# A change to a kernel

A Trainium2 kernel in raw Bass. Each change is traced through the code before it is run; then its result is given, and at the end why.

## The inputs

From the reference program:

~~~python
D_MODEL = 1024
BATCH = 1
SEQ = 512
DEPTH = 1
CHUNK = 64
MEM_LEN = 256
Q_BLOCK = 128
EPS = 1e-6
RET_HEADS = 4
RET_DK = D_MODEL // RET_HEADS
RET_DV = 2 * RET_DK
RET_THETA_BASE = 10000.0
DIFF_HEADS = 8
DIFF_DK = D_MODEL // (2 * DIFF_HEADS)
DIFF_DV = 2 * DIFF_DK
ROPE_THETA = 500000.0
ROT_DIM = DIFF_DK // 4
LAMBDA_INIT_SCALE = 0.1
MEM_HEADS = 4
MEM_DH = D_MODEL // MEM_HEADS
D_FF = 2816
N_BRANCHES = 3
RET_QK_W = RET_HEADS * RET_DK
RET_V_W = RET_HEADS * RET_DV
DIFF_QK_W = DIFF_HEADS * 2 * DIFF_DK
DIFF_V_W = DIFF_HEADS * DIFF_DV
MEM_Q_W = MEM_HEADS * MEM_DH
GATE_W = N_BRANCHES * D_MODEL
IN_SPLITS = (RET_QK_W, RET_QK_W, RET_V_W, RET_V_W, DIFF_QK_W, DIFF_QK_W, DIFF_V_W, MEM_Q_W, GATE_W)
D_IN = int(sum(IN_SPLITS))
IN_OFFSETS = tuple(int(o) for o in np.cumsum(IN_SPLITS)[:-1])
DEPTH_2 = 2
A_HEADS = 4
A_DK = 128
A_DV = 128
CONV_K = 4
B_HEADS = 4
B_DK = 128
B_DV = 128
C_HEADS = 16
C_KV_HEADS = 4
C_GROUP = C_HEADS // C_KV_HEADS
C_HD = 64
def setup_inputs(seed=0):
    out = dict(first_inputs(seed))
    for name, value in second_inputs(seed + 1).items():
        if name != "x":
            out[name + "_2"] = value
    return out
def setup_inputs(seed=0):
    import zlib
    import numpy as np
    out = dict(_drawn_inputs(seed))
    spreads = {}
    factors = {'b_gate': 8.0,
     'mem_norm': 8.0,
     'mem_q_norm': 8.0,
     'mem_k_norm': 8.0,
     'i_bias_b_2': 200.0,
     'diff_q_norm': 7.387,
     'diff_k_norm': 8.0,
     'diff_lambda_q1': 6.206,
     'diff_lambda_k1': 8.0,
     'diff_lambda_q2': 6.114,
     'diff_lambda_k2': 8.0,
     'diff_subln': 6.778,
     'ffn2_norm': 7.231,
     'sinks_c_2': 2.765}
    for name, (base, spread) in spreads.items():
        noise = np.random.default_rng([zlib.crc32(name.encode()), seed]).standard_normal(out[name].shape)
        drawn = base * np.exp(spread * noise) if base else spread * noise
        out[name] = __import__('jax').numpy.asarray(drawn.astype(out[name].dtype))
    for name, factor in factors.items():
        out[name] = (out[name] * factor).astype(out[name].dtype)
    return out
~~~

## The kernel

This version passes the check below. Parts that the changes do not touch are left out, as marked.

~~~python
from contextlib import ExitStack
import math
import numpy as np
import concourse.bass as bass
from concourse import mybir
F32 = mybir.dt.float32
F32R = mybir.dt.float32r
I32 = mybir.dt.int32
ALU = mybir.AluOpType
ACT = mybir.ActivationFunctionType
AX = mybir.AxisListType.X
T = 512
D = 1024
EPS = 1e-6
PT = 4
RR = 4
RS = 6
NTMP = 7
AHEAD = 1
NSLOT = 20
NSM = 640
LAM_INIT = 0.8 - 0.6 * math.exp(-0.3 * 0)
C_ID, C_ONE, C_TRI, C_SWD, C_SWC, C_MD, C_BAND, C_B2, C_INV, C_LV = 0, 128, 256, 384, 512, 640, 768, 1024, 1026, 1032
NCST = C_LV + 7 * 128
def constants():
# ... lines 26 to 48 left out
    c[:, C_INV + 2] = np.tile(cinv, 4)
# ... lines 50 to 63 left out
def _cols(a, n):
    return np.ascontiguousarray(np.asarray(a).reshape(n, 128).T)
def _rep(a, n):
    return np.broadcast_to(np.asarray(a).reshape(1, n), (128, n))
QORDER = [(8 * p + j, 8 * p + 4 + j) for p in range(2) for j in range(4)]
LAMS = ("diff_lambda_q1", "diff_lambda_k1", "diff_lambda_q2", "diff_lambda_k2")
def _bq(i):
    b = np.asarray(i["b_qkv_c_2"]).reshape(-1)
    out = np.zeros((128, 10), np.float32)
    for t, (a, c) in enumerate(QORDER):
        out[0:64, t] = b[64 * a:64 * a + 64]
        out[64:128, t] = b[64 * c:64 * c + 64]
    out[:, 8] = b[1024:1152]
    out[:, 9] = b[1152:1280]
    return out
VEC = [
# ... lines 80 to 84 left out
    ("dq", 1, lambda i: np.tile(np.asarray(i["diff_q_norm"]).reshape(64, 1), (2, 1))),
    ("dk", 1, lambda i: np.tile(np.asarray(i["diff_k_norm"]).reshape(64, 1), (2, 1))),
# ... lines 87 to 105 left out
VOFF = {}
NVEC = 0
# ... lines 108 to 110 left out
KNOWN = {}
class Marks:
    def __init__(self, ctx, nc, known):
        self.ctx, self.nc, self.known = ctx, nc, known
        self.sems, self.count, self.value, self.step = {}, {}, {}, 0
    def sem(self, part):
        if part not in self.sems:
            self.sems[part] = self.ctx.enter_context(self.nc.semaphore(part))
        return self.sems[part]
    def up(self, engine, name, *i, by=1):
        part = engine + "_" + name.partition("_")[0]
        self.count[part] = self.count.get(part, 0) + by
        assert (name, *i) not in self.value, (name, *i)
        self.value[name, *i] = part, self.count[part], self.step
        return self.sem(part), by
    def at(self, name, *i):
        if not self.known:
            return self.sem("any"), 1
        part, count, _ = self.known[name, *i]
        return self.sem(part), count
    def step_of(self, name, *i):
        return self.known[name, *i][2] if self.known else 0
WHOLE = ("n1", "nmix", "nff", "nfin", "na", "nr", "nf0", "nc1", "nf1")
GROUPS = [[0, 1]] + [list(range(g, g + 4)) for g in range(2, 22, 4)]
WG, WU, WD = ("ffn1_w_gate", "ffn2_w_gate"), ("ffn1_w_up", "ffn2_w_up"), ("ffn1_w_down", "ffn2_w_down")
O_RQ, O_RK, O_RV, O_RG, O_DQ, O_DK, O_DV, O_MQ, O_G = 0, 1024, 2048, 4096, 6144, 7168, 8192, 9216, 10240
BOFF = 2056
MQS = (0, 1, 4, 2, 3, 5, 6, 7)
SLOT = [dict(q=0, k=1, v=2, T=3, qd=4, L=5, at=6, U=7, X=8), dict(q=9, k=10, v=11, T=12, qd=13, L=14, at=15, U=16, X=17),
# ... lines 140 to 179 left out
        before = f[:2] if f[0][0] == "r_out" else f[:1]
# ... lines 181 to 237 left out
    def ml(h, first=True):
        return ([("m_q", h), ("m_k", h), ("m_og", h)] if first else []) + [
            ("m_w", h), ("m_sc", h, 0), ("m_sc", h, 1), ("m_sc", h, 2), ("m_sc", h, 3), ("m_nd", h), ("m_f", h), ("m_fin", h)]
# ... lines 241 to 253 left out
def plan_mixout(n, w):
    return [("to", n, m) for m in range(8)]
# ... lines 256 to 288 left out
def plan():
    p = plan_ffn(0) + plan_ret() + plan_diff() + plan_mem() + plan_ffn(1) + plan_ab()
    p += [("o_open", "w_out_ab_2", k) for k in (0, 1, 2, 4, 5, 6, 7, 3)] + [("ple", 0, 0)] + [("to", "nab", m) for m in range(8)]
    p += plan_feed(0, "nab", "nf0", "ns0")
    p += plan_swa() + [("ple", 1, 0)] + [("to", "nco", m) for m in range(8)]
    return p + plan_feed(1, "nco", "nf1", "ns1")
# ... lines 295 to 301 left out
        elif kind in ("nqm", "nkm"):
# ... lines 303 to 309 left out
        elif kind in ("r_fac", "d_t1", "m_f"):
# ... lines 311 to 334 left out
PLAN = split(plan())
LATE = {"vector": {}, "scalar": {}, "gpsimd": {}}
def turns(engine):
    place = {s: n + LATE[engine][s] + math.copysign(0.5, LATE[engine][s]) if s in LATE[engine] else n for n, s in enumerate(PLAN)}
    return sorted((p, min(n, math.floor(p)), s) for n, (s, p) in enumerate(place.items()))
MUL, ADD, SUB, MAX, MIN, POW = ALU.mult, ALU.add, ALU.subtract, ALU.max, ALU.min, ALU.pow
TWO_PI_HI, TWO_PI_MID = 6.28125, float(np.float32(0.0019350051879882812))
TURN = (TWO_PI_HI, TWO_PI_MID, float(2 * math.pi - TWO_PI_HI - TWO_PI_MID))
PI_LO = float(np.float32(3.1415925))
MAGIC = 12582912.0
def program(nc, x_in, mem_in, p_in, pos1, pos2, lam_in, vec_in, cst_in, dm_in, wst, out, total, dry=False):
    blocks = []
    with ExitStack() as ctx:
        sb = lambda n, s, d=F32: ctx.enter_context(nc.sbuf_tensor(n, s, d))
        PS = ctx.enter_context(nc.psum_tensor("PS", [128, 8, 512], F32))
        X = sb("X", [128, 8, T])
        HH, HL = sb("HH", [128, 8, T], F32R), sb("HL", [128, 8, T], F32R)
        AH, AL = sb("AH", [128, 8, T], F32R), sb("AL", [128, 8, T], F32R)
        ACC = sb("ACC", [128, 8, T])
        AR = sb("AR", [128, NSLOT, T])
        RAW = sb("RAW", [128, RR, PT * 128])
        WH, WL = sb("WH", [128, RS, PT * 128], F32R), sb("WL", [128, RS, PT * 128], F32R)
        CST = sb("CST", [128, NCST])
        TAB = sb("TAB", [128, 4, T])
        VC = sb("VC", [128, NVEC])
        TMP = sb("TMP", [128, NTMP, T])
        SM = sb("SM", [128, NSM])
        LAM = sb("LAM", [128, 8])
        RBT = sb("RBT", [128, T + 256])
        RB, RBM = RBT[:, 0:T], RBT[:, T:T + 256]
        SC = sb("SC", [128, 16, 16])
        SR = sb("SR", [128, 4, 16])
        Z = sb("Z", [128, 6, 32])
        marks = Marks(ctx, nc, {} if dry else KNOWN)
        at = marks.at
# ... lines 370 to 378 left out
        x, acc, ar, tmp, tab = [(lambda i, a=a: a[:, i, :]) for a in (X, ACC, AR, TMP, TAB)]
        DM = AR[:, 16:20, :].rearrange("p a t -> p (a t)")
# ... lines 381 to 391 left out
        def small(stage, key, n):
            if (stage, key) not in place:
                place[stage, key] = place.get(stage, 0)
                place[stage] = place[stage, key] + n
                assert place[stage] <= NSM, (stage, key)
            a = place[stage, key]
            return SM[:, a:a + n]
        NORM = {"n1": ("a", 1 / D, 8, 4, 1, 1.0), "nmix": ("b", 1 / D, 8, 4, 1, 1.0), "nmem": ("c", 1 / D, 8, 2, 1, 1.0),
# ... lines 400 to 411 left out
        NORM["nkm"] = ("c", 1 / 256, 4, 2, 4, 1.0)
        def last(n):
            return NORM[n][2] - (1 if (n if isinstance(n, str) else n[0]) in WHOLE else 2)
        def nw(n):
            st, _, _, nt, ncol, _ = NORM[n]
            key = n if isinstance(n, str) else (n[0], n[1] % 2)
            return small(st, key, 3 * nt * ncol).rearrange("p (a c) -> p a c", a=3)
        def nwt(n, a):
            return nw(n)[:, a, :].rearrange("p (t c) -> p t c", t=NORM[n][3])
        def nr(n):
            return nwt(n, 2)
        mem_gain = small("c", "mem_gain", 2)
        mem_scale = small("c", "mem_scale", 16).rearrange("p (t c) -> p t c", t=4)
        def eighth(h):
            return small("b", ("d_eighth", h % 2), 8).rearrange("p (t c) -> p t c", t=4)
        def d_stats(h):
            return small("b", ("d_st", h % 2), 32).rearrange("p (t c) -> p t c", t=4)
        def d_once(h):
            return small("b", ("d_once", h % 2), 4).rearrange("p (t c) -> p t c", c=1)
        def q_scale(h):
            return small("e", ("q_scale", h), 4).rearrange("p (t c) -> p t c", c=1)
        def sq(n, k):
            s, a, b = {"na": (0, 1, 2), "nmem": (6, 0, 1), "nf0": (0, 1, 2), "nf1": (0, 1, 2), "nc1": (0, 1, 2)}.get(n, (6, 4, 5))
            return tmp(s if k == 0 else (a, b)[(k - 1) % 2])
        bank_of, last_out, given, turn, lent = {}, [None] * 8, [0] * 8, [0], {}
        started = []
        def lend(label):
            i = min(range(8), key=lambda b: (marks.step_of(*last_out[b]) if last_out[b] else -1, given[b]))
            turn[0] += 1
            given[i] = turn[0]
            before, last_out[i], bank_of[label] = last_out[i], label, i
            return [before] if before else []
        def psum(*label):
            return PS[:, bank_of[label], :]
        def tensor(e):
            def up(name, *i):
                return marks.up("pe", name, *i)
            def bank(*label):
                for mark in lend(label):
                    e.wait_ge(*at(*mark))
                return PS[:, bank_of[label], :]
            def block(name, l, rows, cols):
                i = len(blocks)
                p, c = i // PT, (i % PT) * 128
                blocks.append((name, l, rows, cols))
                if i % PT == 0:
                    e.wait_ge(*at("panel_hi", p))
                return i, WH[:, p % RS, c:c + 128], WL[:, p % RS, c:c + 128]
            def mm(o, l, r, a, z):
                return e.matmul(o, l, r, start=a, stop=z, skip_group_check=True)
            def mm3(o, w, xh, xl, a, z, need_lo=None):
                i, h, lo = w
                first = mm(o, h, xh, a, False)
                if i % PT == 0 and i:
                    first.then_inc(*up("panel_used", i // PT - 1))
                if need_lo:
                    e.wait_ge(*at(*need_lo))
                mm(o, h, xl, False, False)
                if i % PT == 0:
                    e.wait_ge(*at("panel_lo", i // PT))
                return mm(o, lo, xh, False, z)
            def lin(done, label, name, l, cols, ks, opd="H", need=None, n=T, rows=0, rowlist=None):
                o = bank(*label)[:, 0:n]
                hh, ll = (HH, HL) if opd == "H" else (AH, AL)
                for j, k in enumerate(ks):
                    w = block(name, l, rowlist[j] if rowlist else [(rows + 128 * j, 1, 128)], cols)
                    hi, lo = need(k) if need else (None, None)
                    if hi:
                        e.wait_ge(*at(*hi))
                    z = mm3(o, w, hh[:, k, 0:n], ll[:, k, 0:n], j == 0, j == len(ks) - 1, lo)
                z.then_inc(*up("mm", *done))
            def row_of(outs, k, first, last, tiles, opd, need=None, done=None, rowlist=None):
                hh, ll = (HH, HL) if opd == "H" else (AH, AL)
                for j, (o, (name, l, cols)) in enumerate(zip(outs, tiles)):
                    w = block(name, l, rowlist[k] if rowlist else [(128 * k, 1, 128)], cols)
                    hi, lo = need if need and j == 0 else (None, None)
                    if hi:
                        e.wait_ge(*at(*hi))
                    z = mm3(o, w, hh[:, k, :], ll[:, k, :], first, last, lo)
                if done:
                    z.then_inc(*up("mm", *done))
            def tok_row(outs, k, name, l, col, ncol, opd, first, last, done=None):
                hh, ll = (HH, HL) if opd == "H" else (AH, AL)
                ws = [block(name, l, [(128 * k, 1, 128)], [(col + 128 * j, 1, 128)]) for j in range(ncol // 128)]
# ... lines 496 to 510 left out
            def columns(o, col, q, ind, first, nt=4):
                for t in range(nt):
                    z = mm(o[:, 64 * t + col:64 * t + col + ind.shape[1]], quarter(q, t), ind, first and t == 0, True)
                return z
            def turned(label, done, src, n=4):
                o = bank(*label)
                for t in range(n):
                    z = e.transpose(quarter(o, t), src(t), ident)
                z.then_inc(*up("mm", *done))
            def spread(n, label, done, col=0):
                e.wait_ge(*at("factor", n))
                r = nr(n)
                turned(label, done, lambda t: r[:, t, col:col + 1].to_broadcast([128, 128]), NORM[n][3])
# ... lines 524 to 526 left out
            for marks.step, (kind, *i) in enumerate(PLAN):
                started.append(-(-len(blocks) // PT))
                if kind == "fac":
                    n = i[0]
                    K = NORM[n][2]
                    o = bank("factor", n)
                    e.wait_ge(*at("gathered_fin" if n == "nfin" else "gathered", n, last(n)))
                    z = columns(o, 0, sq(n, 0), one1, True, NORM[n][3])
                    if last(n) < K - 1:
                        e.wait_ge(*at("square", n, K - 1))
                        z = columns(o, 0, sq(n, K - 1), one1, False, NORM[n][3])
                    z.then_inc(*up("mm", "fac", n))
                elif kind == "bc":
# ... lines 540 to 934 left out
                elif kind == "to":
                    n, m = i
                    if m > 2 and n == "nab":
                        lin(("to", n, m), ("mix_out", n, m), "w_out_ab_2", 0, cc(128 * m), range(8), "A")
                    elif m > 2:
                        lin(("to", n, m), ("mix_out", n, m), "w_o_c_2", 0, cc(128 * m), range(8), "A", rowlist=SWA_ROWS)
                elif kind == "grow" and i[0] in ("nab", "nco"):
                    n, k = ({"nab": "nf0", "nco": "nf1"}[i[0]], i[1])
                    lent[n, k] = lend(("lo", n, k))
                elif kind == "pf":
                    l, m = i
                    lin(("pf", l, m), ("ple", l, m), "w_ple_2", l, cc(128 * m), range(2), "H",
                        (lambda k: (("ple_hi", l, m // 4, k), ("ple_lo", l, m // 4, k))) if m % 4 == 0 else None)
                elif kind == "u_open":
                    l, k = i
# ... lines 950 to 962 left out
                    l, g, m = i
                    lin(("d", l, g, m), ("ff_acc", l, g, m), "w_down_2", l, cc(128 * m), [4 * (g % 2) + j for j in range(4)], "A",
                        (lambda k: (("u_hi", l, 4 * g + k % 4), ("u_lo", l, 4 * g + k % 4))) if m == 0 else None, rows=512 * g)
                elif kind == "e_open":
                    l, k = i
                    if k == 0:
                        opened[kind] = [bank("ple_gate", l, m) for m in range(4)]
                    row_of(opened[kind], k, k == 0, k == 7, [("w_ple_gate_2", l, cc(128 * m)) for m in range(4)], "A",
                           (("gate_hi", l, k), ("gate_lo", l, k)), ("e", l, 3) if k == 7 else None)
                elif kind == "e":
                    l, m = i
                    if m > 3:
                        lin(("e", l, m), ("ple_gate", l, m), "w_ple_gate_2", l, cc(128 * m), range(8), "A")
                elif kind == "so":
                    k = i[0]
                    if k == 0:
                        opened[kind] = [bank("sq", u) for u in (8, 9, 0)]
                    row_of(opened[kind], k, k == 0, k == 7, [("w_qkv_c_2", 0, SWA_COLS[u]) for u in (8, 9, 0)], "H",
                           (("hi", "nc1", k), ("lo", "nc1", k)), ("sl", 0) if k == 7 else None)
# ... lines 982 to 1025 left out
        SWA_COLS = [[(64 * a, 1, 64), (64 * c, 1, 64)] for a, c in QORDER] + [[(1024, 1, 128)], [(1152, 1, 128)]]
        SWA_ROWS = [[(64 * a, 1, 64), (64 * c, 1, 64)] for a, c in QORDER]
# ... lines 1028 to 1031 left out
        def vector(e):
            def up(name, *i):
                return marks.up("dve", name, *i)
            def tt(o, a, b, op):
                return e.tensor_tensor(o, a, b, op)
            def ts(o, a, s1, s2, op0, op1=None):
                return e.tensor_scalar(o, a, s1, s2, op0, op1) if op1 is not None else e.tensor_scalar(o, a, s1, None, op0)
            def stt(o, a, s, b, op0, op1):
                return e.scalar_tensor_tensor(out=o, in0=a, scalar=s, in1=b, op0=op0, op1=op1)
            def held(n, a):
                _, _, _, nt, nc_, _ = NORM[n]
                return (psum("d_eighth", n[1]) if n[0] == "nd" else psum("factor", n))[:, 0:64 * nt].rearrange("p (t c) -> p t c", t=nt)[:, :, a * nc_:a * nc_ + nc_]
            def variance(n, done=None):
                mult = NORM[n][1]
                e.wait_ge(*at("mm", *(done or ("fac", n))))
                ts(nwt(n, 0), held(n, 0), mult, EPS, MUL, ADD).then_inc(*up("var", n))
                ts(held(n, 1), held(n, 0), mult, EPS, MUL, ADD).then_inc(*up("var_held", n))
            def scaled_variance(n, pre):
                mult = NORM[n][1]
                e.wait_ge(*at("mm", "fac", n))
                stt(held(n, 2), held(n, 0), mult, pre, MUL, MUL).then_inc(*up("var_once", n))
                e.wait_ge(*at("var_once", n))
                tt(held(n, 2), held(n, 2), pre, MUL).then_inc(*up("var_twice", n))
                e.wait_ge(*at("var_twice", n))
                ts(nwt(n, 0), held(n, 2), EPS, None, ADD).then_inc(*up("var", n))
                ts(held(n, 1), held(n, 2), EPS, None, ADD).then_inc(*up("var_held", n))
# ... lines 1058 to 1073 left out
            def low(n, k, src, w):
                e.wait_ge(*at("hi", n, k))
                stt(HL[:, k, :], src, w, f32(HH[:, k, :]), MUL, SUB).then_inc(*up("lo", n, k))
            def gather(n, k):
                e.wait_ge(*at("square", n, k))
                if k > 1:
                    e.wait_ge(*at("gathered_fin", n, k - 1))
                tt(sq(n, 0), sq(n, 0), sq(n, k), ADD).then_inc(*up("gathered_fin", n, k))
            def masked(h, lv):
                mask = CST[:, C_LV + 128 * lv:C_LV + 128 * lv + 128].unsqueeze(1).to_broadcast([128, 4, 128])
                tt(as4(tmp(5 + h % 2)), as4(slot(h, "L")), mask, MUL).then_inc(*up("masked", h, lv))
# ... lines 1085 to 1093 left out
            for marks.step, _, (kind, *i) in turns("vector"):
                if kind == "fac":
                    n = i[0]
                    if n == "na":
                        e.wait_ge(*at("factor", "nfin"))
                        scaled_variance(n, nr("nfin"))
                    else:
# ... lines 1101 to 1128 left out
                elif kind == "f_open":
                    f, k = i
                    if f == 0:
                        if k == 4:
                            e.wait_ge(*at("cst"))
                        low("n1", k, x(k), vcol("ffn1", k))
                elif kind == "f_up":
                    f, gi, j, m = i
                    q, r = tmp(m % 2), tmp(2 + m % 2)
                    e.wait_ge(*at("mm", *(("f_open", f) if m < 2 else ("gate", f, m))))
                    tt(q, psum("gate", f, m), RB, MUL).then_inc(*up("gate", f, m))
                    if m > 1:
                        e.wait_ge(*at("act_lo", f, m - 2))
# ... lines 1142 to 1506 left out
                elif kind == "LT":
                    h = i[0]
                    L = slot(h, "L")
# ... lines 1510 to 1643 left out
                elif kind == "xs":
                    k = i[0]
                    if k == 0:
                        e.wait_ge(*at("mm", "xs"))
                        e.wait_ge(*at("square", "na", 7))
                    stt(x(k), x(k), vcol("fin", k), psum("x_fin", 7), MUL, MUL).then_inc(*up("x_fin", k))
                elif kind == "grow":
                    n, k = i
                    g = {"nab": 8, "ns0": 24, "nco": 40, "ns1": 56}[n]
                    if k == 0:
                        e.wait_ge(*at("mm", "bc", n))
                        e.wait_ge(*at("square", n, 7))
                    if n in ("nab", "nco"):
                        nf = {"nab": "nf0", "nco": "nf1"}[n]
                        o = new = psum("lo", nf, k)
                        for mark in lent[nf, k]:
                            e.wait_ge(*at(*mark))
                    else:
                        o, new = acc(k), x(k)
                        e.wait_ge(*at("x_kept", {"ns0": "nf0", "ns1": "nf1"}[n], k))
                    stt(o, acc(k), gains(g + k), psum("rb", n), MUL, MUL).then_inc(*up("grown", n, k) if k < 7 else up("rb", n))
                    e.wait_ge(*(at("grown", n, k) if k < 7 else at("rb", n)))
                    tt(new, x(k), o, ADD).then_inc(*up("x_new", n, k))
                elif kind == "hp":
                    n, k = i
                    e.wait_ge(*at("x_new", "nab" if n == "nf0" else "nco", k))
                    low(n, k, psum("lo", n, k), gains({"nf0": 16, "nf1": 48}[n] + k))
                elif kind == "u":
                    l, g, j = i
# ... lines 1673 to 1682 left out
                    else:
                        e.wait_ge(*at("ff_acc", l, g - 1, m))
                        tt(acc(m), acc(m), psum("ff_acc", l, g, m), ADD).then_inc(*up("ff_acc", l, g, m))
                elif kind == "ap":
                    l, k = i
                    e.wait_ge(*at("gate_hi", l, k))
                    tt(AL[:, k, :], x(k), f32(AH[:, k, :]), SUB).then_inc(*up("gate_lo", l, k))
                elif kind == "e":
                    l, m = i
                    q = tmp(3 + m % 2)
                    e.wait_ge(*at("ple_gate", l, m))
                    tt(q, q, ar(m), MUL).then_inc(*up("ple_term", l, m))
                    e.wait_ge(*at("ple_term", l, m))
                    tt(x(m), x(m), q, ADD).then_inc(*up("x_ple", l, m))
                    if l == 0:
                        e.wait_ge(*at("x_ple", l, m))
                        low("nc1", m, x(m), gains(32 + m))
                elif kind == "sq":
                    u = i[0]
                    e.wait_ge(*at("mm", "sl", 0 if u in (8, 9) else u))
                    tt(ar(u), psum("sq", u), RB, MUL).then_inc(*up("sq", u))
                elif kind == "sv":
                    if i[0] == 7:
# ... lines 1706 to 1717 left out
                elif kind == "ss":
# ... lines 1719 to 1742 left out
                    ts(st[:, 2, :], top, -1.0, None, MUL).then_inc(*up("s_neg", n))
                    tt(s4(3), sk, t4, SUB).then_inc(*up("s_sink", n))
                elif kind == "sx":
                    n = i[0]
# ... lines 1747 to 1753 left out
                elif kind == "sc":
                    u = i[0]
                    e.wait_ge(*at("swa_hi", u))
                    tt(AL[:, u, :], psum("swa_lo", u), f32(AH[:, u, :]), SUB).then_inc(*up("swa_lo", u))
        def starts(s):
            n = -(-len(blocks) // PT)
            if PLAN[s][:2] == ("f_open", 0):
                return min(PLAN[s][2] + 3, RS)
            return min(n, started[s + 1] - 1 + RS)
        def scalar(e):
            def up(name, *i):
                return marks.up("act", name, *i)
            def act(o, a, f, bias=None, scale=1.0, accum=None):
                kw = {"scale": scale}
                if bias is not None:
                    kw["bias"] = bias
                if accum is not None:
                    kw["accum_out"] = accum
                return e.activation(o, a, f, **kw)
            def square(n, k, src, scale=1.0):
                nt = NORM[n][3]
                if k > 2:
                    e.wait_ge(*at("gathered_fin" if n == "nfin" else "gathered", n, k - 2))
                act(sq(n, k)[:, 0:128 * nt], src, ACT.Square, scale=scale).then_inc(*up("square", n, k))
            def high(n, k, src, w):
                act(HH[:, k, :], src, ACT.Copy, scale=w).then_inc(*up("hi", n, k))
            gains = lambda i: vcol("gains", i)
            panels = 0
            e.wait_ge(*at("vec"))
            for marks.step, s, (kind, *i) in turns("scalar"):
# ... lines 1784 to 1788 left out
                while panels < starts(s):
                    p = panels
                    e.wait_ge(*at(f"raw{p % RR}", p))
                    if p >= RS:
                        e.wait_ge(*at("panel_used", p - RS))
                    act(WH[:, p % RS, :], RAW[:, p % RR, :], ACT.Copy).then_inc(*up("panel_hi", p))
                    panels += 1
                if kind == "f_up":
# ... lines 1797 to 1802 left out
                    elif j == 0 and f:
                        e.wait_ge(*at("mm", "wo", 7))
                    act(AH[:, 4 * (gi % 2) + j, :], tmp(2 + m % 2), ACT.Copy).then_inc(*up("act_hi", f, m))
                elif kind == "f_down" and i[1] == 5:
                    f, gi, m = i
# ... lines 1808 to 2018 left out
                elif kind == "fin":
                    h = i[0]
                    e.wait_ge(*at("d_out_act", h))
                    act(AH[:, h, :], slot(h, "T"), ACT.Copy).then_inc(*up("ab_hi", h))
                elif kind == "m_og":
                    h = i[0]
                    e.wait_ge(*at("m_og", h))
                    act(acc(6), acc(6), ACT.Sigmoid).then_inc(*up("m_sig", h))
                elif kind == "m_v" and i[1] == 7:
                    p = i[0]
                    e.wait_ge(*at("mm", "m_v", p))
                    e.wait_ge(*(at("mm", "m_num", 1) if p else at("factor", "na")))
                    for t in range(4):
                        act(m_value(t), psum("m_v", p, t)[:, 0:256], ACT.Copy, scale=nr("na")[:, t, 0:1]).then_inc(*up("m_v", p, t))
                elif kind == "m_w":
                    h = i[0]
# ... lines 2035 to 2037 left out
                elif kind == "m_n":
                    h = i[0]
                    e.wait_ge(*at("mm", "m_num", h))
                    if h:
                        e.wait_ge(*at("ab_lo", 3 + h))
                    act(acc(1), psum("m_o", h), ACT.Copy).then_inc(*up("m_o", h))
                    e.wait_ge(*at("m_o", h))
                    act(acc(7), acc(1), ACT.Square).then_inc(*up("m_square", h))
                elif kind == "m_fin":
                    h = i[0]
                    e.wait_ge(*at("m_act", h))
                    act(AH[:, 4 + h, :], acc(1), ACT.Copy).then_inc(*up("ab_hi", 4 + h))
                elif kind == "to":
                    n, m = i
                    e.wait_ge(*at("mm", "to", n, max(m, 2)))
                    if n == "nab":
                        act(acc(m), psum("mix_out", n, m), ACT.Copy).then_inc(*up("mix_out", n, m))
                    else:
                        act(acc(m), psum("mix_out", n, m), ACT.Identity, bias=vcol("bo", m)).then_inc(*up("mix_out", n, m))
                    e.wait_ge(*at("mix_out", n, m))
                    square(n, m, acc(m))
                elif kind == "ple":
# ... lines 2060 to 2064 left out
                    for k in range(2):
                        e.wait_ge(*at(f"p{k}", l, t))
                        act(HH[:, k, :], tmp(2 + k), ACT.Copy).then_inc(*up("ple_hi", l, t, k))
                elif kind == "pf":
                    l, m = i
                    e.wait_ge(*at("mm", "pf", l, m))
                    act(ar(m), psum("ple", l, m), ACT.Copy).then_inc(*up("ple", l, m))
                elif kind == "hp":
                    n, k = i
                    e.wait_ge(*at("x_new", "nab" if n == "nf0" else "nco", k))
                    if k == 0:
                        e.wait_ge(*at("mm", "pf", int(n == "nf1"), 3))
                    act(x(k), psum("lo", n, k), ACT.Copy).then_inc(*up("x_kept", n, k))
                    square(n, k, psum("lo", n, k))
                    high(n, k, psum("lo", n, k), gains({"nf0": 16, "nf1": 48}[n] + k))
                elif kind == "u":
                    l, g, j = i
                    m = 4 * g + j
                    e.wait_ge(*at("relu", l, m))
                    act(tmp(m % 4), tmp(m % 4), ACT.Square).then_inc(*up("relu_sq", l, m))
                    e.wait_ge(*at("relu_sq", l, m))
                    if j == 0 and g > 1:
                        e.wait_ge(*at("mm", "d", l, g - 2, 7))
                    elif m == 0:
                        e.wait_ge(*at("mm", "to", ("nab", "nco")[l], 7))
                    act(AH[:, 4 * (g % 2) + j, :], tmp(m % 4), ACT.Copy).then_inc(*up("u_hi", l, m))
                elif kind == "d" and i[1] == 7:
                    l, g, m = i
                    e.wait_ge(*at("ff_acc", l, g, m))
                    square(("ns0", "ns1")[l], m, acc(m))
                elif kind == "ap":
                    l, k = i
                    e.wait_ge(*at("x_new", ("ns0", "ns1")[l], k))
                    if k == 0:
                        e.wait_ge(*at("mm", "d", l, 7, 7))
                    act(AH[:, k, :], x(k), ACT.Copy).then_inc(*up("gate_hi", l, k))
                elif kind == "e":
                    l, m = i
                    e.wait_ge(*at("mm", "e", l, max(m, 3)))
                    if m > 1:
                        e.wait_ge(*at("x_ple", l, m - 2))
                    act(tmp(3 + m % 2), psum("ple_gate", l, m), ACT.Sigmoid).then_inc(*up("ple_gate", l, m))
                    if l == 0:
                        e.wait_ge(*at("x_ple", l, m))
                        if m == 0:
                            e.wait_ge(*at("mm", "pf", 0, 7))
                        high("nc1", m, x(m), gains(32 + m))
                        square("nc1", m, x(m))
                elif kind == "sq":
                    u = i[0]
                    e.wait_ge(*at("sq", u))
                    act(ar(u), ar(u), ACT.Identity, bias=vcol("bq", u)).then_inc(*up("s_bias", u))
                elif kind == "ss":
                    n = i[0]
# ... lines 2119 to 2123 left out
                elif kind == "st":
                    n, q = i
                    e.wait_ge(*at("mm", "st", n, q))
                    if n > 3 and n % 2 == 0 and q == 0:
                        e.wait_ge(*at("mm", "sp", n // 2 - 2))
                    act(s_pt(n // 2)[:, 2 * (n % 2) + q, :], psum("s_turned", n, q), ACT.Copy).then_inc(*up("s_turned", n, q))
                elif kind == "sp":
                    u = i[0]
                    e.wait_ge(*at("mm", "sp", u))
                    act(AH[:, u, :], psum("swa_lo", u), ACT.Copy).then_inc(*up("swa_hi", u))
        def gpsimd(e):
            def up(name, *i):
                return marks.up("pool", name, *i)
            def tt(o, a, b, op):
                return e.tensor_tensor(o, a, b, op)
            def gather(n, k):
                e.wait_ge(*at("square", n, k))
                if k > 1:
                    e.wait_ge(*at("gathered", n, k - 1))
                w = 128 * NORM[n][3]
                tt(sq(n, 0)[:, 0:w], sq(n, 0)[:, 0:w], sq(n, k)[:, 0:w], ADD).then_inc(*up("gathered", n, k))
            def power(n):
                w, nc_ = nw(n), NORM[n][3] * NORM[n][4]
                e.wait_ge(*at("var", n))
                tt(w[:, 1, :], w[:, 0, :], neghalf.to_broadcast([128, nc_]), POW).then_inc(*up("root", n))
            panels = 0
            e.wait_ge(*at("vec"))
            for marks.step, s, (kind, *i) in turns("gpsimd"):
                while panels < starts(s):
                    p = panels
                    h = WH[:, p % RS, :]
                    e.wait_ge(*at("panel_hi", p))
                    tt(WL[:, p % RS, :], RAW[:, p % RR, :], f32(h), SUB).then_inc(*up("panel_lo", p))
                    panels += 1
                if kind == "fac":
                    power(i[0])
                elif kind in ("r_fac", "d_f", "d_t1", "fk", "fq", "zf", "m_f"):
                    power(({"r_fac": "nr", "d_f": "nd", "d_t1": "nt", "fk": "nk", "fq": "nq", "zf": "no", "m_f": "nml"}[kind], i[0]))
                elif kind in ("nqm", "nkm"):
                    power(kind)
                elif kind == "f_open" and i[0] == 0 and 0 < i[1] <= last("n1"):
                    gather("n1", i[1])
                elif kind == "f_up":
                    f, gi, j, m = i
                    k = 4 * (gi % 2) + j
                    e.wait_ge(*at("act_hi", f, m))
                    tt(AL[:, k, :], tmp(2 + m % 2), f32(AH[:, k, :]), SUB).then_inc(*up("act_lo", f, m))
                elif kind == "f_down" and i[1] == 5 and 0 < i[2] <= last(("nmix", "na")[i[0]]):
                    gather(("nmix", "na")[i[0]], i[2])
# ... lines 2173 to 2182 left out
                elif kind == "r_fin":
                    h = i[0]
                    for m in range(4):
                        k = 4 * (h % 2) + m
                        e.wait_ge(*at("r_hi", h, m))
                        tt(AL[:, k, :], tmp(m), f32(AH[:, k, :]), SUB).then_inc(*up("r_lo", h, m))
                elif kind == "r_out" and i[0] == 3:
                    m = i[1]
# ... lines 2191 to 2201 left out
                elif kind == "d_t2":
                    h = i[0]
                    e.wait_ge(*at("do_hi", h))
                    tt(AL[:, h, :], tmp(6), f32(AH[:, h, :]), SUB).then_inc(*up("do_lo", h))
                elif kind in ("mq", "mk") and i[0] % 2:
                    m = i[0]
# ... lines 2208 to 2215 left out
                elif kind == "fin":
                    h = i[0]
                    e.wait_ge(*at("ab_hi", h))
                    tt(AL[:, h, :], slot(h, "T"), f32(AH[:, h, :]), SUB).then_inc(*up("ab_lo", h))
                elif kind == "m_fin":
                    h = i[0]
                    e.wait_ge(*at("ab_hi", 4 + h))
                    tt(AL[:, 4 + h, :], acc(1), f32(AH[:, 4 + h, :]), SUB).then_inc(*up("ab_lo", 4 + h))
                elif kind == "to" and 0 < i[1] <= last(i[0]):
                    gather(i[0], i[1])
# ... lines 2226 to 2253 left out
            def land(name, *i):
                return marks.up("dma", name, *i, by=16)
# ... lines 2256 to 2259 left out
            def panel(p):
                if p >= RR:
                    e.wait_ge(*at("panel_lo", p - RR))
                e.dma_start(RAW[:, p % RR, :], wst[p]).then_inc(*land(f"raw{p % RR}", p))
# ... lines 2264 to 2327 left out
def _declare(bacc, npan):
    nc = bacc.Bacc("TRN2", target_bir_lowering=False, num_devices=1)
    shapes = {
        "x": ((D, T), F32), "mem": ((D, 256), F32), "p": ((2, 256, T), F32), "pos1": ((128, T), I32),
        "pos2": ((128, T), I32), "lam": ((128, 256), F32), "vec": ((128, NVEC), F32), "cst": ((128, NCST), F32), "dm": ((128, 2048), F32),
        "wst": ((max(npan, 1), 128, PT * 128), F32),
    }
    args = [nc.dram_tensor(f"in_{k}", s, d, kind="ExternalInput").ap() for k, (s, d) in shapes.items()]
    args.append(nc.dram_tensor("out_0", (D, T), F32, kind="ExternalOutput").ap())
    return nc, args
# ... lines 2338 to 2362 left out
~~~

## The check

Each version is built for the chip and then run in the instruction-level simulator with its race detector on. The run must end, and the outputs must be finite and agree with the reference within bounds. A version can fail by a data race, a semaphore race, a deadlock, NaN or inf, wrong values, a read of memory that it has not written, or a refusal by the build. The simulator fills memory that was never written with NaN and refuses most reads of bytes that still belong to an earlier tile.

## Change 1, to the kernel above

~~~diff
--- before.py
+++ after.py
@@ -430,17 +430,25 @@
             return small("b", ("d_once", h % 2), 4).rearrange("p (t c) -> p t c", c=1)
         def q_scale(h):
             return small("e", ("q_scale", h), 4).rearrange("p (t c) -> p t c", c=1)
+        def grown(n, k):
+            return {"nab": ("lo", "nf0", k), "nco": ("lo", "nf1", k), "ns0": ("gate_lo", 0, k), "ns1": ("gate_lo", 1, k)}[n]
+        def added(l, m):
+            return ("x_ple", 1, m) if l else ("lo", "nc1", m)
         def sq(n, k):
             s, a, b = {"na": (0, 1, 2), "nmem": (6, 0, 1), "nf0": (0, 1, 2), "nf1": (0, 1, 2), "nc1": (0, 1, 2)}.get(n, (6, 4, 5))
             return tmp(s if k == 0 else (a, b)[(k - 1) % 2])
         bank_of, last_out, given, turn, lent = {}, [None] * 8, [0] * 8, [0], {}
         started = []
+        def takers(label):
+            if label[0] == "lo" and label[1] in ("nf0", "nf1", "nc1"):
+                return [("square", label[1], label[2])]
+            return [("gate_kept", *label[1:])] if label[0] == "gate_lo" else []
         def lend(label):
             i = min(range(8), key=lambda b: (marks.step_of(*last_out[b]) if last_out[b] else -1, given[b]))
             turn[0] += 1
             given[i] = turn[0]
             before, last_out[i], bank_of[label] = last_out[i], label, i
-            return [before] if before else []
+            return [before] + takers(before) if before else []
         def psum(*label):
             return PS[:, bank_of[label], :]
         def tensor(e):
@@ -938,9 +946,8 @@
                         lin(("to", n, m), ("mix_out", n, m), "w_out_ab_2", 0, cc(128 * m), range(8), "A")
                     elif m > 2:
                         lin(("to", n, m), ("mix_out", n, m), "w_o_c_2", 0, cc(128 * m), range(8), "A", rowlist=SWA_ROWS)
-                elif kind == "grow" and i[0] in ("nab", "nco"):
-                    n, k = ({"nab": "nf0", "nco": "nf1"}[i[0]], i[1])
-                    lent[n, k] = lend(("lo", n, k))
+                elif kind == "grow":
+                    lent[tuple(i)] = lend(grown(*i))
                 elif kind == "pf":
                     l, m = i
                     lin(("pf", l, m), ("ple", l, m), "w_ple_2", l, cc(128 * m), range(2), "H",
@@ -966,13 +973,13 @@
                 elif kind == "e_open":
                     l, k = i
                     if k == 0:
-                        opened[kind] = [bank("ple_gate", l, m) for m in range(4)]
+                        opened[kind] = [bank(*added(l, m)) for m in range(4)]
                     row_of(opened[kind], k, k == 0, k == 7, [("w_ple_gate_2", l, cc(128 * m)) for m in range(4)], "A",
                            (("gate_hi", l, k), ("gate_lo", l, k)), ("e", l, 3) if k == 7 else None)
                 elif kind == "e":
                     l, m = i
                     if m > 3:
-                        lin(("e", l, m), ("ple_gate", l, m), "w_ple_gate_2", l, cc(128 * m), range(8), "A")
+                        lin(("e", l, m), added(l, m), "w_ple_gate_2", l, cc(128 * m), range(8), "A")
                 elif kind == "so":
                     k = i[0]
                     if k == 0:
@@ -1653,17 +1660,14 @@
                     if k == 0:
                         e.wait_ge(*at("mm", "bc", n))
                         e.wait_ge(*at("square", n, 7))
-                    if n in ("nab", "nco"):
-                        nf = {"nab": "nf0", "nco": "nf1"}[n]
-                        o = new = psum("lo", nf, k)
-                        for mark in lent[nf, k]:
-                            e.wait_ge(*at(*mark))
-                    else:
-                        o, new = acc(k), x(k)
-                        e.wait_ge(*at("x_kept", {"ns0": "nf0", "ns1": "nf1"}[n], k))
+                    o = psum(*grown(n, k))
+                    for mark in lent[n, k]:
+                        e.wait_ge(*at(*mark))
+                    if n in ("ns0", "nco", "ns1"):
+                        e.wait_ge(*at("x_kept", {"ns0": "nf0", "nco": "nc1", "ns1": "nf1"}[n], k))
                     stt(o, acc(k), gains(g + k), psum("rb", n), MUL, MUL).then_inc(*up("grown", n, k) if k < 7 else up("rb", n))
                     e.wait_ge(*(at("grown", n, k) if k < 7 else at("rb", n)))
-                    tt(new, x(k), o, ADD).then_inc(*up("x_new", n, k))
+                    tt(o, x(k), o, ADD).then_inc(*up("x_new", n, k))
                 elif kind == "hp":
                     n, k = i
                     e.wait_ge(*at("x_new", "nab" if n == "nf0" else "nco", k))
@@ -1686,17 +1690,18 @@
                 elif kind == "ap":
                     l, k = i
                     e.wait_ge(*at("gate_hi", l, k))
-                    tt(AL[:, k, :], x(k), f32(AH[:, k, :]), SUB).then_inc(*up("gate_lo", l, k))
+                    tt(AL[:, k, :], psum("gate_lo", l, k), f32(AH[:, k, :]), SUB).then_inc(*up("gate_lo", l, k))
                 elif kind == "e":
                     l, m = i
-                    q = tmp(3 + m % 2)
+                    q = psum(*added(l, m))
                     e.wait_ge(*at("ple_gate", l, m))
                     tt(q, q, ar(m), MUL).then_inc(*up("ple_term", l, m))
                     e.wait_ge(*at("ple_term", l, m))
-                    tt(x(m), x(m), q, ADD).then_inc(*up("x_ple", l, m))
+                    e.wait_ge(*at("gate_kept", l, m))
+                    tt(x(m) if l else q, x(m), q, ADD).then_inc(*up("x_ple", l, m))
                     if l == 0:
                         e.wait_ge(*at("x_ple", l, m))
-                        low("nc1", m, x(m), gains(32 + m))
+                        low("nc1", m, q, gains(32 + m))
                 elif kind == "sq":
                     u = i[0]
                     e.wait_ge(*at("mm", "sl", 0 if u in (8, 9) else u))
@@ -2074,9 +2079,9 @@
                     e.wait_ge(*at("x_new", "nab" if n == "nf0" else "nco", k))
                     if k == 0:
                         e.wait_ge(*at("mm", "pf", int(n == "nf1"), 3))
+                    high(n, k, psum("lo", n, k), gains({"nf0": 16, "nf1": 48}[n] + k))
                     act(x(k), psum("lo", n, k), ACT.Copy).then_inc(*up("x_kept", n, k))
                     square(n, k, psum("lo", n, k))
-                    high(n, k, psum("lo", n, k), gains({"nf0": 16, "nf1": 48}[n] + k))
                 elif kind == "u":
                     l, g, j = i
                     m = 4 * g + j
@@ -2097,19 +2102,20 @@
                     e.wait_ge(*at("x_new", ("ns0", "ns1")[l], k))
                     if k == 0:
                         e.wait_ge(*at("mm", "d", l, 7, 7))
-                    act(AH[:, k, :], x(k), ACT.Copy).then_inc(*up("gate_hi", l, k))
+                    act(AH[:, k, :], psum("gate_lo", l, k), ACT.Copy).then_inc(*up("gate_hi", l, k))
+                    act(x(k), psum("gate_lo", l, k), ACT.Copy).then_inc(*up("gate_kept", l, k))
                 elif kind == "e":
                     l, m = i
                     e.wait_ge(*at("mm", "e", l, max(m, 3)))
-                    if m > 1:
-                        e.wait_ge(*at("x_ple", l, m - 2))
-                    act(tmp(3 + m % 2), psum("ple_gate", l, m), ACT.Sigmoid).then_inc(*up("ple_gate", l, m))
+                    q = psum(*added(l, m))
+                    act(q, q, ACT.Sigmoid).then_inc(*up("ple_gate", l, m))
                     if l == 0:
                         e.wait_ge(*at("x_ple", l, m))
                         if m == 0:
                             e.wait_ge(*at("mm", "pf", 0, 7))
-                        high("nc1", m, x(m), gains(32 + m))
-                        square("nc1", m, x(m))
+                        high("nc1", m, q, gains(32 + m))
+                        act(x(m), q, ACT.Copy).then_inc(*up("x_kept", "nc1", m))
+                        square("nc1", m, q)
                 elif kind == "sq":
                     u = i[0]
                     e.wait_ge(*at("sq", u))
~~~

### Trace

1. The hunks, in order.
- `grown`, `added`: PSUM labels. `ns0`/`ns1` map to `("gate_lo", l, k)`; `added` gives `("lo","nc1",m)` for l=0 and `("x_ple",1,m)` for l=1.
- `takers`, `lend`: lending a bank also returns ScalarE marks `square` or `gate_kept` of the previous label.
- Tensor `grow`: lends a bank for all four n; key `lent[n, k]`.
- Tensor `e_open`, `e`: banks are labelled `added(l, m)` instead of `ple_gate`.
- Vector `grow`: result always in PSUM; new `x_kept` wait for `nco`.
- Vector `ap`: reads `psum("gate_lo", l, k)`.
- Vector `e`: `q` is PSUM; new wait on `gate_kept`; l=0 leaves the sum in PSUM.
- Scalar `hp`: `high` moves ahead of the copy and the square.
- Scalar `ap`: reads PSUM; new copy into `x(k)` marked `gate_kept`.
- Scalar `e`: sigmoid in place in PSUM; wait on `x_ple, m-2` removed; new copy `x_kept, nc1`.

2. Does every new mark exist? `gate_lo` is raised in vector `ap`, `gate_kept` in scalar `ap`, `("lo","nc1",m)` by `low`, `("square","nc1",m)` by `square`, `("x_ple",1,m)` in vector `e`, `("x_kept","nc1",m)` in scalar `e` for l=0. Keys agree: `lent[tuple(i)]` is written and `lent[n, k]` read. Marks `x_kept` and `x_new` lie on `act_x` and `dve_x`, counted in issue order per engine. No name is missing.

3. Are the operands legal? The Trainium skill, PSUM — Partial Sum Buffer, allows a VectorE instruction one tensor input from PSUM and only 4-byte writes. `stt(o, acc(k), ..., psum("rb", n))` has one PSUM input; `tt(o, x(k), o, ADD)`, `tt(q, q, ar(m), MUL)`, `tt(AL, psum, f32(AH))` and `low(..., q, ...)` each have one. All are fp32. GpSimd touches none of them: `gather` reads `sq` in TMP.

4. Bank reuse. A new owner waits for the label mark (VectorE's last read) and the taker (ScalarE's last read). For `gate_lo` banks these are `gate_lo` and `gate_kept`. For `lo` banks they are `lo` and `square`; after the reorder `square` is the last ScalarE reader in `hp` and in `e`. For `("x_ple",1,m)` the last access is the add that raises the mark, and it follows the sigmoid through `ple_gate` and `ple_term`. Reuse is covered on all three labels.

5. Bank count. `grow, ns0, k` holds the `rb` bank, released only at k=7, plus one bank per k until `ap, k` ends. At most seven banks remain, so k=7 at the latest must take a bank whose `ap` step precedes it in the vector and scalar order. `plan_feed` is left out, so the interleaving of `grow` and `ap`, and a possible cycle, cannot be formed.

6. Two engines on one bank: `ap`, k=0, l=0. Call the bank B.
- Vector `grow` writes B, raises `x_new`.
- Scalar waits `x_new`, then `act(AH[:,0,:], B)` raises `gate_hi`.
- Scalar next issues `act(x(0), B)`, with no wait.
- Vector waits `gate_hi` only, then `tt(AL[:,0,:], B, ...)` reads B.

Both the `gate_kept` copy and the `AL` subtraction are released by the same event, and neither waits on the other. Each reads all 128 partitions, 512 fp32 columns, the whole 2 KiB bank. The Trainium skill, PSUM — Partial Sum Buffer, states that two different engines on one bank and quadrant at once raise a collision, a ScalarE read against a VectorE read included. The pair recurs for k=1..7 and l=1: 16 times.

7. The same question for `hp`, k=0, n=`nf0`. Before the change the scalar order was copy, square, `high`. `low` waits on `hi`, which was ScalarE's last read of the bank; ScalarE's queue is strict FIFO, so its reads were over before VectorE read. The passing code thus kept the engines apart on this bank. After the change `high` comes first and raises `hi`; `low` then reads `psum("lo","nf0",0)` while `act(x(0), psum(...))` and `square` read it. `low` waits only on `x_new` and `hi`. No line orders it against those two reads. `hp, nf0` precedes `ap, 0`, since `grow, ns0` waits on `x_kept, nf0`.

8. And for `e`, l=0, m=0. TensorE writes q, raises `mm e 0 3`; the sigmoid waits for it; VectorE waits `ple_gate`, multiplies, waits `ple_term` and `gate_kept`, adds, raises `x_ple`; scalar waits `x_ple`, `high` raises `hi`. So far each handover is waited on. Then `low("nc1",0,q)` runs after `hi` while `act(x(0), q)` and `square` read q. This is the third unordered pair of reads. For l=1 only the sigmoid uses ScalarE, and the chain is closed.

9. SBUF hazards on `x`. Scalar `ap` writes `x(k)` after `x_new`, the completion of VectorE's read of `x(k)`. Vector `e` reads it after `gate_kept`. Scalar `e` writes `x(m)` after `x_ple`. `grow, nco` reads it after `x_kept, nc1`. Two ScalarE writes of `x(k)`, `x_kept, nf0` then `gate_kept`, are linked through `grow, ns0`, which waits on the first and raises `x_new`. For l=1, `x(m)` is written by VectorE under `x_ple` as before. These close.

10. Removed items. The wait on `x_ple, m-2` guarded `tmp(3 + m % 2)`, no longer used here; each m owns a bank. Later users of `tmp(3)` and `tmp(4)` have one reader fewer. `grow, ns0` no longer writes `acc(k)` or `x(k)`; it still reads `acc(k)`, and the next writers of `acc` follow through matmuls that depend on `gate_lo`. In `hp` the write of `HH[:,k,:]` is still behind `x_new` and, at k=0, `mm pf`. Readers of `x` in left-out lines between `e, 0` and `grow, nco` cannot be checked.

11. Values. `o = acc*gain*rb`, then `o = x + o`; hi, lo and the kept copy all come from `o`. In `e`, `x + sigmoid(gate)*ar(m)`. The arithmetic is unchanged. A later `lin` starts with `start=True`, so engine-written data in a lent bank is overwritten.

12. Weighing. Marks, operands, SBUF ordering and arithmetic hold on the printed lines. The unordered ScalarE and VectorE reads of one PSUM bank exist on every schedule as missing edges, first at `hp, nf0, 0`, then in `ap` and `e`. They are read against read, so the data would be right in a simulator that lets them through; whether the detector counts such a pair as a bank conflict is not printed. The earlier order in `hp`, with `high` last, avoided exactly this overlap, while the new `takers` suits a design that tolerates concurrent readers. A deadlock from step 5 is only possible and comes later. The forecast is a PSUM bank conflict, with a real chance that shared reads are tolerated.

Verdict before the run: it fails with a data race (chance of passing: 42 in 100).

### Result

The version failed with a data race.

~~~text
PsumBankConflict: PSUM bank conflict (core 0): DVE READ(PS) and the earlier Activation READ(PS) both use PSUM bank 1, partitions 0-31, and nothing orders them: the earlier instruction is Activation instruction #1316 and engine DVE is only synchronized with Activation instructions through #1314.
Prior Instruction I-26752 : ACT Activation out=[dt.float32@TMP_set:[[3584, 128], [1, 512]]] in=[dt.float32@PS_set+512:[[4096, 128], [1, 512]], 0, 1, 0] func=ActivationFunctionType.Square  update:S[act_square]++1
Current Instruction I-21933 : DVE TensorScalarPtr wait:S[act_hi]>=33 out=[dt.float32r@HL_set:[[4096, 128], [1, 512]]] in=[dt.float32@PS_set+512:[[4096, 128], [1, 512]], dt.float32@VC_set+89:[[496, 128], [1, 1]], dt.float32@HH_set:[[4096, 128], [1, 512]]] op0=AluOpType.mult reverse0=False op1=AluOpType.subtract reverse1=False apply_transpose=False is_tensor_scalar_addr=False is_scalar_tensor_tensor=True is_tensor_tensor_scan=False negate_second_output=False  update:S[dve_lo]++1
~~~

## Trying a fix

Step 7 found this fault: PS bank 1 is read by DVE #I-21933, the subtraction in `low`, after `S[act_hi]>=33` while Activation #1316, the `Square`, is unordered with it; DVE is synchronized only through #1314. Steps 6 and 8 name the same slip in `ap` and `e`, so all three need a wait.

~~~diff
--- before.py
+++ after.py
@@ -1672,4 +1672,5 @@
                     n, k = i
                     e.wait_ge(*at("x_new", "nab" if n == "nf0" else "nco", k))
+                    e.wait_ge(*at("square", n, k))
                     low(n, k, psum("lo", n, k), gains({"nf0": 16, "nf1": 48}[n] + k))
                 elif kind == "u":
@@ -1691,4 +1692,5 @@
                     l, k = i
                     e.wait_ge(*at("gate_hi", l, k))
+                    e.wait_ge(*at("gate_kept", l, k))
                     tt(AL[:, k, :], psum("gate_lo", l, k), f32(AH[:, k, :]), SUB).then_inc(*up("gate_lo", l, k))
                 elif kind == "e":
@@ -1702,4 +1704,5 @@
                     if l == 0:
                         e.wait_ge(*at("x_ple", l, m))
+                        e.wait_ge(*at("square", "nc1", m))
                         low("nc1", m, q, gains(32 + m))
                 elif kind == "sq":
~~~

Each VectorE read now follows ScalarE's last read of that bank: `square` in `hp` and `e`, `gate_kept` in `ap`. ScalarE needs nothing from those VectorE reads first, and `square` waits only on earlier gathers, so no cycle shows in the printed lines. Semaphore counts stay unchanged. The main risk is hidden: if `grow` 7 precedes every `ap`, its lent bank may be that of `rb`, a deadlock. The plan that decides this is left out. Chance of passing: 77 in 100.

The patched version passed the check.

The pass confirms that the three added waits leave no bank conflict or deadlock that the check reports; the version was not run on a chip. It cures the fault and keeps `high` and the `gate_hi` copy first on ScalarE. VectorE's subtractions give up their overlap with ScalarE's later reads of the bank. The waits from `takers` are now redundant, as is the wait on `gate_hi` in `ap`. The try's "Each VectorE read" holds for the three subtractions but not for every read: in `e` at l=0 the multiply and the add read the bank before ScalarE's last reads of it, and `x_ple` orders those. The waits in `ap` and `e` were not tested alone. The forecast's deadlock over the `rb` bank was a guess at the left-out plan and did not occur.

## Why change 1 failed

The rule is in the Trainium skill, PSUM — Partial Sum Buffer: two engines on one bank and quadrant at once collide, read against read included. Before the change `high` stood last in `hp`, so the wait on `hi` covered ScalarE's other reads of the bank. In `ap` and `e` both engines read `x` in SBUF.

On a chip. By that page it would raise `PSUM_COLLISION` when the reads overlap, and colliding readers mostly get wrong data; not run on a chip.

The trace in hindsight. Step 7 decided it, and its reading holds. Steps 6 and 8 named the same fault in `ap` and `e`; the first run stopped before reporting them, and the patched version adds a wait at each. The doubt of step 12, "whether the detector counts such a pair", is settled: it does, and the cited page had already ruled such reads a collision. Step 5 left a cycle open because `plan_feed` is left out; the patched version lends the banks in the same way and ended without a deadlock. Step 10's last sentence rested on left-out readers of `x`; the pass shows no fault there.

To carry over. When a change reorders or adds ScalarE reads of a PSUM bank that VectorE also reads, check that waits order every ScalarE access to that bank before or after every VectorE access that touches the same quadrant. A mark that VectorE waits on covers only the ScalarE accesses up to the one that raises it; later ones need an order of their own, such as a later mark that VectorE also waits on, or a wait of theirs for VectorE. Two reads by different engines on one bank and quadrant need ordering just as a write does.
